# A change to a kernel

A Trainium2 kernel in Tile. Each change is traced through the code before it is run; then its result is given, and at the end why.

## The inputs

From the reference program:

~~~python
D_MODEL = 1024
BATCH = 1
SEQ = 512
DEPTH = 1
D_RNN = D_MODEL
RNN_HEADS = 8
RNN_HEAD_DIM = D_RNN // RNN_HEADS
RNN_CONV_WIDTH = 4
RGLRU_C = 8.0
D_CONV = D_MODEL
CONF_KERNEL = 31
D_FF = ((8 * D_MODEL // 3 + 127) // 128) * 128
N_BRANCH = 2
N_SUBLAYER = 3
FFN_RES_WEIGHT = 0.5
DEEPNORM_ALPHA = (2.0 * DEPTH) ** 0.25
DEEPNORM_BETA = (8.0 * DEPTH) ** -0.25
LN_EPS = 1e-5
IN_SPLITS = (D_RNN, 2 * D_RNN, 2 * D_RNN + 2 * D_CONV, 2 * D_RNN + 2 * D_CONV + D_MODEL)
D_IN = 2 * D_RNN + 2 * D_CONV + N_BRANCH * D_MODEL
kernel_name = "hybrid_rglru_conformer_deepnorm_adaln"
_first_inputs = setup_inputs
_narrow_inputs = setup_inputs
~~~

The reference program's inputs, by name, type and shape:

~~~text
x: float32 [1, 512, 1024]
c: float32 [1, 1024]
ada_w: float32 [1024, 9216]
ada_b: float32 [9216]
ffn1_w_gate: float32 [1024, 2816]
ffn1_w_up: float32 [1024, 2816]
ffn1_w_down: float32 [2816, 1024]
ln1_g: float32 [1024]
ln1_b: float32 [1024]
w_in: float32 [1024, 6144]
rnn_conv_w: float32 [4, 1024]
rnn_conv_b: float32 [1024]
rglru_w_r: float32 [8, 128, 128]
rglru_b_r: float32 [1024]
rglru_w_i: float32 [8, 128, 128]
rglru_b_i: float32 [1024]
rglru_lambda: float32 [1024]
rnn_w_proj: float32 [1024, 1024]
conf_dw_w: float32 [31, 1024]
conf_dw_b: float32 [1024]
conf_ln_g: float32 [1024]
conf_ln_b: float32 [1024]
conf_w_proj: float32 [1024, 1024]
mix_w_out: float32 [1024, 1024]
ln2_g: float32 [1024]
ln2_b: float32 [1024]
ffn2_w_gate: float32 [1024, 2816]
ffn2_w_up: float32 [1024, 2816]
ffn2_w_down: float32 [2816, 1024]
ln3_g: float32 [1024]
ln3_b: float32 [1024]
~~~

## The kernel

This version passes the check below. Parts that the changes do not touch are left out, as marked.

~~~python
from contextlib import ExitStack
import numpy as np
import concourse.bacc as bacc
import concourse.bass as bass
import concourse.tile as tile
from concourse import mybir
from concourse.bass_utils import run_bass_kernel_spmd
F32 = mybir.dt.float32
F32R = mybir.dt.float32r
AF = mybir.ActivationFunctionType
ALU = mybir.AluOpType
P = 128
T = 512
HT = 256
D = 1024
KC = D // P
ALPHA = 2.0 ** 0.25
EPS = 1e-5
NTAP = 31
PARTS = [(0, 8), (8, 6), (14, 8)]
NPAIR = 14
NSPLIT = 6
TAP = 0.66
LC_MEAN, LC_SUMS = 7, 2
HALVES = (slice(0, HT), slice(HT, T))
FULL = slice(0, T)
_VECS = [
    ("ada_b", 9), ("ln1_g", 1), ("ln1_b", 1), ("rnn_conv_w", 4), ("rnn_conv_b", 1),
    ("rglru_b_r", 1), ("rglru_b_i", 1), ("rglru_lambda", 1),
    ("conf_dw_w", NTAP), ("conf_dw_b", 1), ("conf_ln_g", 1), ("conf_ln_b", 1),
    ("ln2_g", 1), ("ln2_b", 1), ("ln3_g", 1), ("ln3_b", 1),
]
_OFF = {}
_n = 0
for _name, _rows in _VECS:
    _OFF[_name] = _n
    _n += _rows * KC
NFIRST = _OFF["ln1_g"]
IDENT0 = _n
NPRM = _n + P
SH1, SC1, G1, SH2, SC2, G2, SH3, SC3, G3 = range(9)
ADA = [(m, k) for m in (G1, SC2, SH2, G2, SC3, SH3, G3) for k in range(KC)]
STRASSEN = (1024, 1024, 1024, 512)
HI_AHEAD, LO_AHEAD = 4, 3
class Body:
    def __init__(self, ctx, tc, d, stream):
        self.tc, self.nc, self.d = tc, tc.nc, d
        nc = self.nc
        pool = lambda name, bufs, **kw: ctx.enter_context(tc.tile_pool(name=name, bufs=bufs, **kw))
        self.const = pool("const", 1)
        self.pairs = pool("pairs", NPAIR)
        self.rawp = pool("raw", 2)
        self.hip = pool("whi", NSPLIT)
        self.lop = pool("wlo", NSPLIT)
        self.tiny = pool("tiny", 2)
        psum = bass.MemoryType.PSUM
        self.mmp = pool("mm", 6, space=psum)
        self.stp = pool("st", 2, space=psum)
        c = lambda name, shape, dt=F32: self.const.tile(shape, dt, name=name)
        self.sc = self.pair("silu_c")
        self.row = self.pair("row")[0:1]
        nc.sync.dma_start(out=self.row, in_=d["c"].rearrange("p (a b) -> p a b", a=2))
        self.prm = c("prm", [P, NPRM])
        self.ident = self.prm[:, IDENT0 : IDENT0 + P]
        self.ones = c("ones", [P, P])
        nc.vector.memset(self.ones, 1.0)
        self.inv_d = c("inv_d", [P, P])
        nc.vector.memset(self.inv_d, 1.0 / D)
        self.inv_2c = c("inv_2c", [P, P], F32R)
# ... lines 70 to 76 left out
        self.U = c("Uh", [P, KC, T], F32R), c("Ul", [P, KC, T], F32R)
        self.H = c("Hh", [P, KC, T], F32R), c("Hl", [P, KC, T], F32R)
        self.slabs = stream
        self.units = [(s, o, n) for s, (_, widths) in enumerate(stream) for o, n in _offsets(widths)]
        self.raws, self.his, self.los = [], [], []
        self.sums = {}
        self.cur = 0
        self.time = 0
        self.due = {}
        self.back = []
        self.budget = 0.0
        self.credit = 0.0
        self.lo_engine = nc.vector
        self.quick = []
        self.waiting, self.active = [], []
        self.active_from, self.last_step, self.steps = {}, {}, 0
        self.done, self.after, self.ending = [], {}, {}
        self.CV = [None] * 4
    def vec(self, name, row=0):
        o = _OFF[name] + row * KC
        return self.prm[:, o : o + KC]
    def col(self, name, k, row=0):
        o = _OFF[name] + row * KC + k
        return self.prm[:, o : o + 1]
    def modv(self, j):
        return self.mod[:, j * KC : (j + 1) * KC]
    def new_drv(self):
        i = self.ndrv
        self.ndrv += 1
        return self.drv[:, i * KC : (i + 1) * KC]
    def pair(self, name):
        return self.pairs.tile([P, 2, T], F32, tag="p", name=name)
    def bank(self, name):
        return self.mmp.tile([P, T], F32, tag="mm", name=name)
    def stat(self, name):
        return self.stp.tile([P, T], F32, tag="st", name=name)
    def hi(self, out, src):
        self.nc.scalar.copy(out=out, in_=src)
    def lo(self, out, src, hi, engine=None):
        (engine or self.nc.vector).tensor_tensor(out=out, in0=src, in1=hi.bitcast(F32), op=ALU.subtract)
    def defer(self, slots, fn):
        self.due.setdefault(self.time + slots, []).append(fn)
    def slot(self):
        self.time += 1
        for fn in self.due.pop(self.time, ()):
            fn()
        self.hi_to(self.cur + HI_AHEAD)
        self.lo_to(self.cur + LO_AHEAD)
        if self.is_strassen(self.cur + HI_AHEAD + 1):
            self.source(self.cur + HI_AHEAD + 1)
        self.checkpoint()
    def checkpoint(self):
        quick, self.quick = self.quick, []
        for n, fn in quick:
            if n:
                self.quick.append((n - 1, fn))
            else:
                fn()
        self.background()
    def later(self, cost, fn):
        self.back.append((cost, fn))
    def until(self, condition):
        self.back.append((None, condition))
    def background(self):
        self.credit = min(self.credit, 0.0) + self.budget / 2
        while self.credit > 0 and self.conv_step():
            pass
        if self.waiting or self.active:
            return
        while self.back and self.credit > 0:
            cost, fn = self.back[0]
            if cost is None and not fn():
                return
            self.back.pop(0)
            if cost is not None:
                self.credit -= cost
                fn()
    def drain(self):
        while self.back or self.due or self.waiting or self.active or self.quick:
            self.budget = 1e9
            self.checkpoint()
            self.time += 1
            for fn in self.due.pop(self.time, ()):
                fn()
        self.budget = 0.0
    def load_to(self, s):
        while len(self.raws) <= min(s, len(self.slabs) - 1):
            j = len(self.raws)
            src, widths = self.slabs[j]
            raw = self.rawp.tile([P, 2048], F32, tag="raw", name=f"raw{j}")
            if widths is STRASSEN:
                self.nc.sync.dma_start(out=raw, in_=src)
                self.sums[j] = [None, None]
            else:
                self.nc.sync.dma_start(out=raw[:, : sum(widths)], in_=src)
            self.raws.append(raw)
    def is_strassen(self, i):
        return i < len(self.units) and self.slabs[self.units[i][0]][1] is STRASSEN
    def sums_to(self, s, half):
        self.load_to(s)
        v = self.nc.vector
        a11, a12, a21, a22 = (self.raws[s][:, q * T : (q + 1) * T] for q in range(4))
        if self.sums[s][half] is not None:
            return
        t = self.sums[s][half] = self.pair(f"sum{s}_{half}")
        if half == 0:
            v.tensor_tensor(out=t[:, 0, :], in0=a21, in1=a22, op=ALU.add)
            v.tensor_tensor(out=t[:, 1, :], in0=t[:, 0, :], in1=a11, op=ALU.subtract)
        else:
            v.tensor_tensor(out=t[:, 0, :], in0=a11, in1=a21, op=ALU.subtract)
            v.tensor_tensor(out=t[:, 1, :], in0=a12, in1=self.sums[s][0][:, 1, :], op=ALU.subtract)
    def source(self, i):
        s, o, n = self.units[i]
        if not self.is_strassen(i):
            return self.raws[s][:, o : o + n]
        if o == 0:
            return self.raws[s][:, :n]
        if o == 3072:
            return self.raws[s][:, 3 * T :]
        self.sums_to(s, o // 1024 - 1)
        return self.sums[s][o // 1024 - 1].rearrange("p a b -> p (a b)")
    def hi_to(self, i):
        while len(self.his) <= min(i, len(self.units) - 1):
            j = len(self.his)
            s, o, n = self.units[j]
            self.load_to(s + 1)
            t = self.hip.tile([P, 1024], F32R, tag="hi", name=f"whi{j}")
            self.hi(t[:, :n], self.source(j))
            self.his.append(t)
    def lo_to(self, i):
        self.hi_to(i)
        while len(self.los) <= min(i, len(self.units) - 1):
            j = len(self.los)
            s, o, n = self.units[j]
            t = self.lop.tile([P, 1024], F32R, tag="lo", name=f"wlo{j}")
            self.lo(t[:, :n], self.source(j), self.his[j][:, :n], self.lo_engine)
            self.los.append(t)
    def unit(self):
        self.slot()
        return self.take()
    def take(self):
        i = self.cur
        self.cur += 1
        self.lo_to(i)
        return self.his[i], self.los[i]
    def mm(self, ps, w, x, first, last, more=False):
        t = self.nc.tensor
        t.matmul(ps, lhsT=w[0], rhs=x[0], start=first, stop=False, skip_group_check=more)
        t.matmul(ps, lhsT=w[0], rhs=x[1], start=False, stop=False, skip_group_check=more)
        t.matmul(ps, lhsT=w[1], rhs=x[0], start=False, stop=last, skip_group_check=more)
    def chunk_mm(self, ps, w, x, k, n, cols=FULL):
        b = slice(k * P, (k + 1) * P)
        self.mm(ps[:, cols], (w[0][:, b], w[1][:, b]), (x[0][:, k, cols], x[1][:, k, cols]), k == 0, k == n - 1)
    def group(self, ps, w, x, n=KC, cols=FULL):
        for k in range(n):
            if k == n // 2 and cols is FULL:
                self.checkpoint()
            self.chunk_mm(ps, w, x, k, n, cols)
    def forms(self, at, gg=None, bb=None):
        v, X = self.nc.vector, self.X
        f, self.T4 = {}, {}
        def quadrant(p, h):
            t = f[p, h] = self.pair(f"q{p}{h}").rearrange("p a (b c) -> p (a b) c", b=2)
            if gg is None:
                hi, lo = (x[:, p::2, HALVES[h]] for x in self.U)
                v.tensor_tensor(out=t, in0=hi.bitcast(F32), in1=lo.bitcast(F32), op=ALU.add)
                return
            for m in range(4):
                k = 2 * m + p
                x, a, b = X[:, k, HALVES[h]], gg[:, k : k + 1], bb[:, k : k + 1]
                if p == h:
                    v.tensor_scalar(out=t[:, m, :], in0=x, scalar1=a, scalar2=b, op0=ALU.mult, op1=ALU.add)
                else:
                    self.nc.scalar.activation(out=t[:, m, :], in_=x, func=AF.Identity, scale=a, bias=b)
        def split(n, src):
            hi, lo = (self.pair(f"T{n}{x}").bitcast(F32R).rearrange("p a (b c) -> p (a b) c", b=2) for x in "hl")
            self.T4[n] = hi, lo
            self.hi(hi, src)
            return lambda: self.lo(lo, src, hi)
        def sub(out, a, b):
            v.tensor_tensor(out=out, in0=a, in1=b, op=ALU.subtract)
        lows = {}
        def one():
            sub(f[0, 0], f[0, 1], f[0, 0])
            quadrant(1, 1)
        def two():
            lows[1] = split(1, f[0, 0])
            quadrant(1, 0)
            sub(f[0, 1], f[1, 1], f[0, 1])
            sub(f[1, 1], f[1, 1], f[0, 0])
        def three():
            lows[2] = split(2, f[1, 1])
            lows[3] = split(3, f[0, 1])
            lows[1]()
            sub(f[1, 0], f[1, 0], f[1, 1])
        def four():
            lows[4] = split(4, f[1, 0])
            lows[2]()
            lows[3]()
        quadrant(0, 1)
        quadrant(0, 0)
        for n, fn in enumerate((one, two, three, four, lambda: lows[4]())):
            self.defer(at + n, fn)
    def tick(self):
        self.time += 1
        for fn in self.due.pop(self.time, ()):
            fn()
    def strassen(self, j, before, lead):
# ... lines 285 to 288 left out
        u, w = self.his[i : i + 4], self.los[i : i + 4]
        b, c, a = (self.bank(n)[:, :HT] for n in ("sb", "sc", "sa"))
        t = self.pair(f"sn{j}")
        p1, d1, p5, d2 = t[:, 0, :HT], t[:, 0, HT:], t[:, 1, :HT], t[:, 1, HT:]
        def quad(p, h):
            return [(self.U[0][:, 2 * k + p, HALVES[h]], self.U[1][:, 2 * k + p, HALVES[h]]) for k in range(4)]
        def form(n):
            return [(self.T4[n][0][:, k, :], self.T4[n][1][:, k, :]) for k in range(4)]
        def product(ps, q, half, x, first=False):
            for k in range(4):
                o = slice(half * T + k * P, half * T + (k + 1) * P)
                self.mm(ps, (u[q][:, o], w[q][:, o]), x[k], first and k == 0, k == 3, not first)
        def ahead(n, lo=False):
            if i + 4 + n < len(self.units):
                (self.lo_to if lo else self.hi_to)(i + 4 + n)
        def sums(half):
            if self.is_strassen(i + 4):
                self.sums_to(self.units[i + 4][0], half)
        before = [lambda: None] * (4 - len(before)) + list(before)
        self.tick()
        product(b, 0, 0, quad(0, 0), first=True)
        lead()
        sums(0)
        ahead(0)
        product(c, 1, 0, form(1), first=True)
        s.copy(out=p1, in_=b)
        before.pop(0)()
        ahead(0, True)
        product(b, 1, 1, form(2))
        s.copy(out=p5, in_=c)
        before.pop(0)()
        sums(1)
        product(a, 0, 1, quad(1, 0), first=True)
        s.copy(out=d1, in_=b)
        ahead(1)
        before.pop(0)()
        self.tick()
        product(b, 2, 0, form(3))
        v.tensor_tensor(out=p1, in0=a, in1=p1, op=ALU.add)
        ahead(1, True)
        product(c, 2, 1, quad(1, 1))
        s.copy(out=d2, in_=b)
        before.pop(0)()
        ahead(2)
        product(b, 3, 0, form(4))
        v.tensor_tensor(out=d2, in0=p5, in1=d2, op=ALU.add)
        v.tensor_tensor(out=d1, in0=c, in1=d1, op=ALU.add)
        ahead(2, True)
        ahead(3)
        ahead(3, True)
        h = t[:, 0, :]
        hi = self.H[0][:, j, :]
        def silu():
            s.activation(out=h, in_=h, func=AF.Silu)
        def mult():
            v.tensor_tensor(out=p1, in0=b, in1=p1, op=ALU.mult)
            v.tensor_tensor(out=d1, in0=d2, in1=d1, op=ALU.mult)
        return silu, mult, lambda: self.hi(hi, h), lambda: self.lo(self.H[1][:, j, :], h, hi)
    def ada_sum(self, raw, j):
        self.nc.vector.scalar_tensor_tensor(out=raw, in0=raw, scalar=1.0, in1=self.sc, op0=ALU.mult, op1=ALU.mult,
                                            accum_out=self.mod[:, j : j + 1])
    def ada_queue(self):
        raws = []
        def load():
            if len(raws) < len(ADA):
                m, k = ADA[len(raws)]
                raws.append(self.pair(f"ada{m}_{k}").rearrange("p a b -> p (a b)"))
                self.nc.sync.dma_start(out=raws[-1], in_=self.d["ada"][m, k])
        def step(i):
            m, k = ADA[i]
            self.ada_sum(raws[i], m * KC + k)
            load()
            if k == 0 and i:
                bias(ADA[i - 1][0])
        def bias(m):
            self.nc.vector.tensor_tensor(out=self.modv(m), in0=self.modv(m), in1=self.vec("ada_b", m), op=ALU.add)
        for _ in range(4):
            load()
        for i in range(len(ADA)):
            self.later(1.14, lambda i=i: step(i))
        self.later(0.0, lambda: bias(ADA[-1][0]))
    def gate_col(self, g, weight):
        v = self.new_drv()
        self.nc.vector.tensor_scalar(out=v, in0=self.modv(g), scalar1=1.0, scalar2=weight, op0=ALU.add, op1=ALU.mult)
        return v
    def affine_cols(self, g, b, sc, sh):
        v = self.nc.vector
        gg, bb, ag, ab = (self.new_drv() for _ in range(4))
        v.scalar_tensor_tensor(out=gg, in0=self.modv(sc), scalar=1.0, in1=self.vec(g), op0=ALU.add, op1=ALU.mult)
        v.scalar_tensor_tensor(out=bb, in0=self.modv(sc), scalar=1.0, in1=self.vec(b), op0=ALU.add, op1=ALU.mult)
        v.tensor_tensor(out=bb, in0=bb, in1=self.modv(sh), op=ALU.add)
        v.tensor_scalar(out=ag, in0=self.vec(g), scalar1=ALPHA, scalar2=None, op0=ALU.mult)
        v.tensor_scalar(out=ab, in0=self.vec(b), scalar1=ALPHA, scalar2=None, op0=ALU.mult)
        return gg, bb, ag, ab
    def scale_residual(self, ag, ab, at=0):
        def one(m):
            x = self.X[:, m, :]
            self.nc.gpsimd.tensor_scalar(out=x, in0=x, scalar1=ag[:, m : m + 1], scalar2=ab[:, m : m + 1],
                                         op0=ALU.mult, op1=ALU.add)
        for m in range(KC):
            self.defer(at + m + 1, lambda m=m: one(m))
    def token_means(self, ps, srcs, n):
        nb = n // P
        for j, src in enumerate(srcs):
            for i in range(nb):
                self.nc.tensor.matmul(ps[:, j * nb + i : j * nb + i + 1], lhsT=src[:, i * P : (i + 1) * P],
                                      rhs=self.inv_d[:, 0:1], start=True, stop=True)
    def deviation(self, nm, sq, mean):
        v = self.nc.vector
        nb = sq.shape[1]
        tl = lambda n: self.tiny.tile([P, nb], F32, tag=n, name=f"{nm}_{n}")
        va, y = tl("va"), tl("y")
        if mean is None:
            v.tensor_scalar(out=va, in0=sq, scalar1=EPS, scalar2=None, op0=ALU.add)
        else:
            w = tl("w")
            v.tensor_copy(out=w, in_=mean)
            v.tensor_tensor(out=w, in0=w, in1=w, op=ALU.mult)
            v.tensor_tensor(out=va, in0=sq, in1=w, op=ALU.subtract)
            v.tensor_scalar(out=va, in0=va, scalar1=0.0, scalar2=EPS, op0=ALU.max, op1=ALU.add)
        self.nc.gpsimd.tensor_tensor(out=y, in0=va, in1=self.half[:, :nb], op=ALU.pow)
        return y
    def diagonals(self, nm, y, scalar=False):
        nb = y.shape[1]
        dg = self.pair(f"{nm}_dg")[:, 0, :].rearrange("p (a b) -> p a b", a=4)[:, :nb, :]
        if scalar:
            for i in range(nb):
                self.nc.scalar.mul(out=dg[:, i, :], in_=self.ident, mul=y[:, i : i + 1])
            return dg
        self.nc.vector.tensor_tensor(out=dg, in0=self.ident.unsqueeze(1).broadcast_to([P, nb, P]),
                        in1=y.unsqueeze(2).broadcast_to([P, nb, P]), op=ALU.mult)
        return dg
    @staticmethod
    def over(row, n):
        return row.unsqueeze(1).broadcast_to([P, n, row.shape[1]])
    def tail(self, name, x, g, cuts):
        nc, X = self.nc, self.X
# ... lines 426 to 431 left out
        class Tail:
            def product(self_, h, i):
                self.group(banks[i], units[i], x, KC, cuts[h])
            def residual(self_, h, i):
                c, m = cuts[h], 4 + i
                v.scalar_tensor_tensor(out=X[:, m, c], in0=banks[i][:, c], scalar=g[:, m : m + 1], in1=X[:, m, c],
                                       op0=ALU.mult, op1=ALU.add)
            def square(self_, h, p):
                sq = st[h][p] = self.pair(f"{name}_sq{h}{p}")[:, :, : size[h]]
                nc.scalar.activation(out=sq, in_=X[:, 2 * p : 2 * p + 2, cuts[h]], func=AF.Square)
            def sums(self_, h, p):
                c = cuts[h]
                v.tensor_tensor(out=s2[:, :, c], in0=s2[:, :, c], in1=X[:, 2 * p : 2 * p + 2, c], op=ALU.add)
                v.tensor_tensor(out=q2[:, :, c], in0=q2[:, :, c], in1=st[h][p], op=ALU.add)
            def combine(self_, h):
                c, n = cuts[h], size[h]
                t = st[h]["t"] = self.pair(f"{name}_sum{h}")
                v.tensor_tensor(out=t[:, 0, :n], in0=s2[:, 0, c], in1=s2[:, 1, c], op=ALU.add)
                v.tensor_tensor(out=t[:, 1, :n], in0=q2[:, 0, c], in1=q2[:, 1, c], op=ALU.add)
            def extend(self_, h, m):
                xs, n, t = X[:, m, cuts[h]], size[h], st[h]["t"]
                sq = self.pair(f"{name}_sq{h}{m}")[:, 0, :n]
                nc.scalar.activation(out=sq, in_=xs, func=AF.Square)
                v.tensor_tensor(out=t[:, 0, :n], in0=t[:, 0, :n], in1=xs, op=ALU.add)
                v.tensor_tensor(out=t[:, 1, :n], in0=t[:, 1, :n], in1=sq, op=ALU.add)
            def stats_before(self_, h):
                n, t, nb = size[h], st[h]["t"], size[h] // P
                st[h]["mu"] = self.stat(f"{name}_mean{h}")[:, :n]
                st[h]["rs"] = self.bank(f"{name}_rs{h}")[:, :n]
                tok = st[h]["tok"] = self.bank(f"{name}_tok{h}")
                self.token_means(tok, [t[:, 0, :], t[:, 1, :]], n)
                nc.tensor.matmul(st[h]["mu"], lhsT=self.inv_d, rhs=t[:, 0, :n], start=True, stop=False)
            def stats_last(self_, h, meanwhile):
                m, n, nb, tok = KC - 1, size[h], size[h] // P, st[h]["tok"]
                xs = X[:, m, cuts[h]]
                sq = self.pair(f"{name}_sq{h}{m}")[:, 0, :n]
                nc.scalar.activation(out=sq, in_=xs, func=AF.Square)
                tl = lambda n: self.tiny.tile([P, nb], F32, tag=n, name=f"{name}_{n}")
                em, eq = tl("em"), tl("eq")
                v.tensor_copy(out=em, in_=tok[:, 0:nb])
                v.tensor_scalar(out=eq, in0=tok[:, nb : 2 * nb], scalar1=EPS, scalar2=None, op0=ALU.add)
                meanwhile()
                w, va, y = tl("w"), tl("va"), tl("y")
# ... lines 475 to 479 left out
                for i in range(nb):
                    c = slice(i, i + 1)
                    v.tensor_scalar(out=va[:, c], in0=tok[:, 3 * nb + i : 3 * nb + i + 1], scalar1=w[:, c],
                                    scalar2=EPS, op0=ALU.add, op1=ALU.max)
                nc.gpsimd.tensor_tensor(out=y, in0=va, in1=self.half[:, :nb], op=ALU.pow)
                st[h]["y"] = y
            def share(self_, h):
                t = st[h]["mus"] = self.pair(f"{name}_mus{h}")[:, 0, : size[h]]
                nc.scalar.copy(out=t, in_=st[h]["mu"])
            def sub_pool(self_, h, p):
                xs = X[:, 2 * p : 2 * p + 2, cuts[h]]
                nc.gpsimd.tensor_tensor(out=xs, in0=xs, in1=self.over(st[h]["mus"], 2), op=ALU.subtract)
            def stats(self_, h):
                n, t = size[h], st[h]["t"]
                st[h]["mu"] = self.stat(f"{name}_mean{h}")[:, :n]
                st[h]["rs"] = self.bank(f"{name}_rs{h}")[:, :n]
                self.token_means(st[h]["rs"], [t[:, 0, :], t[:, 1, :]], n)
                nc.tensor.matmul(st[h]["mu"], lhsT=self.inv_d, rhs=t[:, 0, :n], start=True, stop=True)
            def power(self_, h):
                nb, ps = size[h] // P, st[h]["rs"]
                st[h]["y"] = self.deviation(f"{name}{h}", ps[:, nb : 2 * nb], ps[:, 0:nb])
            def diagonal(self_, h):
                st[h]["dg"] = self.diagonals(f"{name}{h}", st[h]["y"], scalar=True)
            def broadcast(self_, h):
                nc.tensor.matmul(st[h]["rs"], lhsT=self.ones, rhs=st[h]["dg"], start=True, stop=True)
            def sub(self_, h, p):
                xs = X[:, 2 * p : 2 * p + 2, cuts[h]]
                v.tensor_tensor(out=xs, in0=xs, in1=self.over(st[h]["mu"], 2), op=ALU.subtract)
            def mul_pool(self_, h, p):
                r = self.pair(f"{name}_rss{h}")[:, 0, : size[h]]
                v.tensor_copy(out=r, in_=st[h]["rs"])
                xs = X[:, 2 * p : 2 * p + 2, cuts[h]]
                nc.gpsimd.tensor_tensor(out=xs, in0=xs, in1=self.over(r, 2), op=ALU.mult)
            def mul(self_, h, p):
                xs = X[:, 2 * p : 2 * p + 2, cuts[h]]
                v.tensor_tensor(out=xs, in0=xs, in1=self.over(st[h]["rs"], 2), op=ALU.mult)
        return Tail()
    def boundary(self, name, x, g, cc):
        nc, X, U = self.nc, self.X, self.U
        gg, bb = cc[:2]
        t = self.tail(name, x, g, HALVES)
        fs = {}
        def scaled(out, h, m):
            k = slice(m, m + 1)
            nc.scalar.activation(out=out, in_=X[:, m, HALVES[h]], func=AF.Identity, scale=gg[:, k], bias=bb[:, k])
        def hi(h, p):
            for m in (2 * p, 2 * p + 1):
                scaled(U[0][:, m, HALVES[h]], h, m)
        def full(h, p, fast=False):
            f = fs[h, p] = self.pair(f"{name}_uf{h}{p}")[:, :, :HT]
            for j in range(2):
                m = 2 * p + j
                if fast:
                    k = slice(m, m + 1)
                    nc.vector.tensor_scalar(out=f[:, j, :], in0=X[:, m, HALVES[h]], scalar1=gg[:, k], scalar2=bb[:, k],
                                            op0=ALU.mult, op1=ALU.add)
                else:
                    scaled(f[:, j, :], h, m)
        def lo(h, p):
            pr = slice(2 * p, 2 * p + 2)
            self.lo(U[1][:, pr, HALVES[h]], fs[h, p], U[0][:, pr, HALVES[h]])
        def head(h, *ks):
            for k in ks:
                for b, w in zip(hb, units):
                    self.chunk_mm(b, w, U, k, KC, HALVES[h])
# ... lines 545 to 631 left out
    def finish(self, name, x, g):
        nc, X = self.nc, self.X
        v = nc.vector
        t = self.tail(name, x, g, HALVES)
        def out(h, p, engines):
            for m, e in zip((2 * p, 2 * p + 1), engines):
                xs, a, b = X[:, m, HALVES[h]], self.col("ln3_g", m), self.col("ln3_b", m)
                if e is nc.scalar:
                    e.activation(out=xs, in_=xs, func=AF.Identity, scale=a, bias=b)
                else:
                    e.tensor_scalar(out=xs, in0=xs, scalar1=a, scalar2=b, op0=ALU.mult, op1=ALU.add)
            ms = slice(2 * p, 2 * p + 2)
            nc.sync.dma_start(out=self.d["out"][:, ms, HALVES[h]], in_=X[:, ms, HALVES[h]])
        act, pool = nc.scalar, nc.gpsimd
        for i in range(4):
            t.product(0, i)
# ... lines 648 to 696 left out
    def ln_front(self, name, x, g):
# ... lines 698 to 718 left out
        q1 = self.pair(name + "_q1")
        nc.scalar.activation(out=q, in_=X[:, 0:2, :], func=AF.Square)
        nc.scalar.activation(out=q1, in_=X[:, 2:4, :], func=AF.Square)
        v.tensor_tensor(out=s, in0=X[:, 0:2, :], in1=X[:, 2:4, :], op=ALU.add)
        v.tensor_tensor(out=q, in0=q, in1=q1, op=ALU.add)
    def swiglu(self, pg, pu, j):
        h = self.swiglu_begin(pg, j)
        return lambda: self.swiglu_end(h, pu, j)
    def swiglu_begin(self, pg, j):
        h = self.pair(f"h{j}")[:, 0, :]
        self.nc.scalar.activation(out=h, in_=pg, func=AF.Silu)
        return h
    def swiglu_steps(self, h, pu, j):
        hi = self.H[0][:, j, :]
        return (lambda: self.nc.vector.tensor_tensor(out=h, in0=pu, in1=h, op=ALU.mult), lambda: self.hi(hi, h),
                lambda: self.lo(self.H[1][:, j, :], h, hi))
    def swiglu_end(self, h, pu, j):
        mult, hi, lo = self.swiglu_steps(h, pu, j)
        mult()
        hi()
        self.defer(1, lo)
    def ffn(self, name, first, gcol, forms=None):
        nc, X = self.nc, self.X
        for p, (f0, nf) in enumerate(PARTS):
            left, lead = (), lambda: None
            for f in range(f0, f0 + nf):
                if f < first:
                    continue
                if self.is_strassen(self.cur):
                    left, lead = self.strassen(f - f0, left, lead), lambda: None
                    continue
                pg, pu = self.bank("g"), self.bank("u")
                self.group(pg, self.unit(), self.U)
                h = self.swiglu_begin(pg, f - f0)
                self.group(pu, self.unit(), self.U)
                if self.is_strassen(self.cur):
                    lead, *left = self.swiglu_steps(h, pu, f - f0)
                else:
                    self.swiglu_end(h, pu, f - f0)
            for fn in left:
                fn()
            if p + 1 == forms:
                self.forms(1)
            if p == 0:
                g = gcol()
            if p == len(PARTS) - 1:
                self.ln_front(name, self.H, g)
                return g
            for m in range(KC):
                ps = self.bank("y")
                self.group(ps, self.unit(), self.H, nf)
                nc.vector.scalar_tensor_tensor(out=X[:, m, :], in0=ps, scalar=g[:, m : m + 1], in1=X[:, m, :],
                                               op0=ALU.mult, op1=ALU.add)
    def startup(self):
        nc, X = self.nc, self.X
        v = nc.vector
        ps = [self.bank(f"st{i}") for i in range(6)] + [self.stat(f"st{i}") for i in range(2)]
        ada, raws, w, uf = {}, {}, {}, {}
        def load_ada(k, m):
            r = ada[k, m] = self.pair(f"ada{m}_{k}").rearrange("p a b -> p (a b)")
            nc.sync.dma_start(out=r, in_=self.d["ada"][m, k])
        def load_x(k):
            nc.sync.dma_start(out=X[:, k, :], in_=self.d["xT"][k])
        def load_w(k, c0=0, c1=2 * T):
            if k % 2 == 0 and c0 == 0:
                raws[k // 2] = self.rawp.tile([P, 2048], F32, tag="raw", name=f"straw{k}")
            r = raws[k // 2][:, k % 2 * 1024 : (k % 2 + 1) * 1024]
            nc.sync.dma_start(out=r[:, c0:c1], in_=self.d["start"][k, :, c0:c1])
            if c1 < 2 * T:
                return
            w[k] = (self.hip.tile([P, 1024], F32R, tag="hi", name=f"sthi{k}"),
                    self.lop.tile([P, 1024], F32R, tag="lo", name=f"stlo{k}"), r)
        def total(k, m):
            j = m * KC + k
            self.ada_sum(ada.pop((k, m)), j)
            c, b = self.mod[:, j : j + 1], self.col("ada_b", k, m)
            if m == SC1:
                v.scalar_tensor_tensor(out=c, in0=c, scalar=1.0, in1=b, op0=ALU.add, op1=ALU.add)
            else:
                v.tensor_tensor(out=c, in0=c, in1=b, op=ALU.add)
        def scaled(k):
            s, h = (self.mod[:, m * KC + k : m * KC + k + 1] for m in (SC1, SH1))
            uf[k] = self.pair(f"uf{k}")[:, 0, :]
            for o in (self.U[0][:, k, :], uf[k]):
                nc.scalar.activation(out=o, in_=X[:, k, :], func=AF.Identity, scale=s, bias=h)
        def low(k):
            self.lo(self.U[1][:, k, :], uf.pop(k), self.U[0][:, k, :])
        def mm(k, a, b, banks=range(8)):
            for i in banks:
                nc.tensor.matmul(ps[i], lhsT=w[k][a][:, i * P : (i + 1) * P], rhs=self.U[b][:, k, :],
                                 start=k == 0 and (a, b) == (0, 0), stop=k == KC - 1 and (a, b) == (1, 0))
        def load(k):
            load_ada(k, SC1)
            load_ada(k, SH1)
            load_x(k)
            load_w(k)
        load_ada(0, SC1)
        load_ada(0, SH1)
        nc.sync.dma_start(out=self.prm[:, :NFIRST], in_=self.d["prm"][:, :NFIRST])
        load_x(0)
        load_w(0, 0, T)
# ... lines 820 to 824 left out
        for i in range(2):
            nc.tensor.matmul(ps[i], lhsT=self.ones[0:1, :], rhs=self.row[:, i, :], start=True, stop=True)
            nc.scalar.activation(out=self.sc[:, i, :], in_=ps[i], func=AF.Silu)
        self.sc = self.sc.rearrange("p a b -> p (a b)")
        for _ in range(5):
            nc.tensor.matmul(ps[7], lhsT=self.ones, rhs=warm, start=True, stop=True)
        total(0, SC1)
        total(0, SH1)
        hi, lo, raw = w[0]
# ... lines 834 to 837 left out
        for k in range(KC):
            n = k + 1
            if k + 2 < KC:
                load(k + 2)
            if k and n < KC:
                total(n, SC1)
            low(k)
# ... lines 845 to 852 left out
            if n < KC:
                mm(k, 0, 1)
                mm(k, 1, 0)
            else:
                self.lo_to(1)
                for i in range(4):
                    mm(k, 0, 1, (i, 4 + i))
                    mm(k, 1, 0, (i, 4 + i))
        nc.sync.dma_start(out=self.prm[:, NFIRST:], in_=self.d["prm"][:, NFIRST:])
        ends = [self.swiglu(ps[i], ps[4 + i], i) for i in range(4)]
        for e in ends:
            e()
        for m in range(KC):
            self.defer(m + 1, lambda m=m: nc.gpsimd.tensor_scalar(
                out=X[:, m, :], in0=X[:, m, :], scalar1=ALPHA, scalar2=None, op0=ALU.mult))
    def conv(self, c, glu):
        self.waiting.append((c, glu))
    def conv_begin(self):
        c, glu = self.waiting.pop(0)
        acc = self.stat(f"cv{c}")
        self.nc.scalar.activation(out=acc, in_=glu, func=AF.Identity, scale=self.col("conf_dw_w", c, NTAP - 1),
                                  bias=self.col("conf_dw_b", c))
        self.active.append([c, glu, acc, 0])
        self.active_from[c] = self.steps + 4
    def conv_step(self):
        while self.waiting and len(self.active) < 2:
            self.conv_begin()
        if not self.active:
            return False
        self.steps += 1
        if self.steps in self.after:
            self.after.pop(self.steps)()
        a = self.ending.pop(self.steps, None)
        if a in self.active:
            self.conv_end(a)
            while self.waiting and len(self.active) < 2:
                self.conv_begin()
        live = [a for a in self.active if a[3] < NTAP - 1]
# ... lines 891 to 905 left out
    def conv_end(self, a):
        c, _, acc, _ = a
        self.nc.scalar.copy(out=self.conv_out(c), in_=acc)
        self.active.remove(a)
        self.done.append(c)
        p = c // 2
        if {2 * p, 2 * p + 1} <= set(self.done) and p < 3:
            self.after[self.steps + 3] = lambda: self.conv_sum(p)
    def conv_out(self, c):
        p = c // 2
        if self.CV[p] is None:
            self.CV[p] = self.pair(f"CV{p}")
        return self.CV[p][:, c % 2, :]
    def conv_sum(self, p):
        v, CV = self.nc.vector, self.CV
        if p == 1:
            self.lc_sum = self.pair("lc_sum")
        if p:
            v.tensor_tensor(out=self.lc_sum, in0=CV[0] if p == 1 else self.lc_sum, in1=CV[p], op=ALU.add)
            self.credit -= 1.14
# ... lines 926 to 929 left out
        def fold(t):
            v.tensor_tensor(out=t[:, 0, :], in0=t[:, 0, :], in1=t[:, 1, :], op=ALU.add)
        def mean():
            st["mu"] = self.stat("lc_mu")
            nc.tensor.matmul(st["mu"], lhsT=self.inv_d, rhs=self.lc_sum[:, 0, :], start=True, stop=True)
# ... lines 935 to 938 left out
        def centre(p):
            self.lo_engine = v
            v.tensor_tensor(out=CV[p], in0=CV[p], in1=self.over(st["mu"], 2), op=ALU.subtract)
        def square(p):
            st[f"q{p}"] = self.pair(f"lc_q{p}")
            nc.scalar.activation(out=st[f"q{p}"], in_=CV[p], func=AF.Square)
        def gather(p):
            v.tensor_tensor(out=st["q0"], in0=st["q0"], in1=st[f"q{p}"], op=ALU.add)
# ... lines 947 to 955 left out
        def sums():
            st["tok"] = self.stat("lc_tok")
            self.token_means(st["tok"], [st["q0"][:, 0, :]], T)
        self.later(0.0, lambda: self.quick.append((LC_SUMS, sums)))
        self.until(lambda: "tok" in st)
        def dev():
            st["dg"] = self.diagonals("lc", self.deviation("lc", st["tok"][:, 0:4], None))
            def bc():
                st["rs"] = self.stat("lc_rs")
                nc.tensor.matmul(st["rs"], lhsT=self.ones, rhs=st["dg"], start=True, stop=True)
            self.quick.append((1, bc))
        self.later(1.6, dev)
        self.until(lambda: "rs" in st)
        def scale(p):
            v.tensor_tensor(out=CV[p], in0=CV[p], in1=self.over(st["rs"], 2), op=ALU.mult)
        def silu(p):
            for j in range(2):
                m = 2 * p + j
                x = CV[p][:, j, :]
                nc.scalar.activation(out=x, in_=x, func=AF.Silu, scale=self.col("conf_ln_g", m), bias=self.col("conf_ln_b", m))
        def split(p):
            hi = self.U[0][:, 2 * p : 2 * p + 2, :]
            self.hi(hi, CV[p])
            return lambda: self.lo(self.U[1][:, 2 * p : 2 * p + 2, :], CV[p], hi)
# ... lines 980 to 990 left out
    def softplus_cols(self):
        v, s = self.nc.vector, self.nc.scalar
        lam = self.vec("rglru_lambda")
        sp, nsp, e, z, z2, q = (self.new_drv() for _ in range(6))
        def begin():
            s.activation(out=e, in_=lam, func=AF.Abs)
            s.activation(out=e, in_=e, func=AF.Exp, scale=-1.0)
            v.memset(q, 1.0 / 17)
        def ratio():
            v.tensor_scalar(out=z2, in0=e, scalar1=2.0, scalar2=None, op0=ALU.add)
            v.reciprocal(out=z2, in_=z2)
            v.tensor_tensor(out=z, in0=e, in1=z2, op=ALU.mult)
            v.tensor_tensor(out=z2, in0=z, in1=z, op=ALU.mult)
        def term(n):
            v.tensor_tensor(out=q, in0=q, in1=z2, op=ALU.mult)
            v.tensor_scalar(out=q, in0=q, scalar1=1.0 / n, scalar2=None, op0=ALU.add)
        def end():
            v.scalar_tensor_tensor(out=q, in0=q, scalar=2.0, in1=z, op0=ALU.mult, op1=ALU.mult)
            v.tensor_scalar(out=z, in0=lam, scalar1=-1.0, scalar2=0.0, op0=ALU.mult, op1=ALU.max)
            v.tensor_tensor(out=q, in0=q, in1=z, op=ALU.add)
            v.tensor_scalar(out=sp, in0=q, scalar1=8.0, scalar2=None, op0=ALU.mult)
            v.tensor_scalar(out=nsp, in0=q, scalar1=-8.0, scalar2=None, op0=ALU.mult)
        self.later(1.0, begin)
        self.later(1.0, ratio)
        for n in range(15, 0, -2):
            self.later(0.5, lambda n=n: term(n))
        self.later(1.0, end)
        return sp, nsp
    def rglru(self, mp, xc, gg, rg, sp, nsp):
        nc = self.nc
        v, s = nc.vector, nc.scalar
        pr = slice(2 * mp, 2 * mp + 2)
        hi, lo = self.H[0][:, pr, :], self.H[1][:, pr, :]
        r, i_, th = self.pair(f"r{mp}"), self.pair(f"i{mp}"), self.pair(f"th{mp}")
        for j in range(2):
            m = 2 * mp + j
            for i, (b, t) in enumerate((("rglru_b_r", r), ("rglru_b_i", i_))):
                ps = self.bank("ri")
                w = slice((2 * i + j) * P, (2 * i + j + 1) * P)
                self.mm(ps, (rg[0][:, w], rg[1][:, w]), (hi[:, j, :], lo[:, j, :]), True, True)
                s.activation(out=t[:, j, :], in_=ps, func=AF.Sigmoid, bias=self.col(b, m))
        for j in range(2):
            m = 2 * mp + j
            s.activation(out=th[:, j, :], in_=r[:, j, :], func=AF.Tanh, scale=sp[:, m : m + 1])
        def gated():
            v.tensor_tensor(out=xc, in0=xc, in1=i_, op=ALU.mult)
        def decay():
            for j in range(2):
                m = 2 * mp + j
                s.activation(out=r[:, j, :], in_=r[:, j, :], func=AF.Exp, scale=nsp[:, m : m + 1])
            s.activation(out=i_, in_=r, func=AF.Square)
        def power():
            v.scalar_tensor_tensor(out=th, in0=i_, scalar=1.0, in1=th, op0=ALU.add, op1=ALU.mult)
        def root():
            s.activation(out=th, in_=th, func=AF.Sqrt)
            self.quick.append((1, scan))
        def scan():
            v.tensor_tensor(out=xc, in0=xc, in1=th, op=ALU.mult)
            for j in range(2):
                v.tensor_tensor_scan(out=i_[:, j, :], data0=r[:, j, :], data1=xc[:, j, :], initial=0.0,
                                     op0=ALU.mult, op1=ALU.add)
        def out():
            v.tensor_tensor(out=i_, in0=i_, in1=gg, op=ALU.mult)
        for n, fn in enumerate((gated, decay, power, root, out, lambda: self.hi(hi, i_), lambda: self.lo(lo, i_, hi))):
            self.defer(n + 1, fn)
    def mixer(self, hb, g, cols):
        nc = self.nc
        v, s = nc.vector, nc.scalar
        self.lo_engine = nc.gpsimd
        gl = {}
        def glu(c, pb=None, pa=None):
            if c % 2 == 0:
                gl[0] = self.pair(f"glu{c}")
            x = gl[0][:, c % 2, :]
            if pb is None:
                pb, pa = self.bank("cb"), self.bank("ca")
                self.group(pb, self.unit(), self.U)
            s.activation(out=x, in_=pb, func=AF.Sigmoid)
            if c > 1:
                self.group(pa, self.unit(), self.U)
            v.tensor_tensor(out=x, in0=pa, in1=x, op=ALU.mult)
            self.conv(c, x)
        self.budget = 4.4
        glu(0, hb[0], hb[1])
        glu(1, hb[2], hb[3])
# ... lines 1076 to 1078 left out
        glu(3)
        self.budget = 3.2
        for mp in range(4):
            xc, gg = self.pair(f"xc{mp}"), self.pair(f"gg{mp}")
            for j in range(2):
                m = 2 * mp + j
                ps = self.bank("xr")
                self.group(ps, self.unit(), self.U)
                x = xc[:, j, :]
                s.activation(out=x, in_=ps, func=AF.Identity, scale=self.col("rnn_conv_w", m, 3),
                             bias=self.col("rnn_conv_b", m))
                for tap in (2, 1, 0):
                    n = 3 - tap
# ... lines 1092 to 1098 left out
            glu(4 + mp)
            pg = [self.bank("gr") for _ in range(2)]
            for j in range(2):
                self.group(pg[j], self.unit(), self.U)
            for j in range(2):
                s.activation(out=gg[:, j, :], in_=pg[j], func=AF.Gelu_apprx_tanh)
            self.defer(2, lambda mp=mp, xc=xc, gg=gg, w=self.take(): self.rglru(mp, xc, gg, w, sp, nsp))
        gates_done = [False]
        self.conv_norm(lambda: gates_done[0])
        self.budget = 4.8
        both = []
        for name in ("ma", "sb"):
            gates = [self.pair(f"{name}{p}") for p in range(4)]
            both.append(gates)
            for m in range(KC):
                ps = self.bank("gate")
                self.group(ps, self.unit(), self.U)
                s.activation(out=gates[m // 2][:, m % 2, :], in_=ps, func=AF.Sigmoid)
        ma, sb = both
        gates_done[0] = True
        for m in range(KC):
            ps = self.bank("ya")
            self.group(ps, self.unit(), self.H)
            t = ma[m // 2][:, m % 2, :]
            v.tensor_tensor(out=t, in0=ps, in1=t, op=ALU.mult)
        self.drain()
        self.lo_engine = nc.vector
        for m in range(KC):
            ps = self.bank("yb")
            self.group(ps, self.unit(), self.U)
            t = sb[m // 2][:, m % 2, :]
            v.tensor_tensor(out=t, in0=ps, in1=t, op=ALU.mult)
            v.tensor_tensor(out=t, in0=t, in1=ma[m // 2][:, m % 2, :], op=ALU.add)
            hi = self.H[0][:, m, :]
            self.hi(hi, t)
            self.defer(1, lambda m=m, t=t, hi=hi: self.lo(self.H[1][:, m, :], t, hi))
        self.ln_front("l2", self.H, g)
    def run(self):
        nc, d, X = self.nc, self.d, self.X
        self.startup()
        self.ada_queue()
        self.softplus = self.softplus_cols()
        self.budget = 2.5
        g1 = self.ffn("l1", 4, lambda: self.gate_col(G1, 0.5), 2)
        self.drain()
        c2 = self.affine_cols("ln1_g", "ln1_b", SC2, SH2)
        hb = self.boundary("l1", self.H, g1, c2)
        g2 = self.gate_col(G2, 1.0)
        self.mixer(hb, g2, c2)
        c3 = self.affine_cols("ln2_g", "ln2_b", SC3, SH3)
        self.budget = 0.0
        hb = self.boundary("l2", self.H, g2, c3)
        self.forms(1, *c3[:2])
        ends = [self.swiglu(hb[2 * i], hb[2 * i + 1], i) for i in range(2)]
        for e in ends:
            e()
        self.scale_residual(*c3[2:], 4)
        g3 = self.ffn("l3", 2, lambda: self.gate_col(G3, 0.5))
        self.finish("l3", self.H, g3)
def _offsets(widths):
    return [(sum(widths[:i]), n) for i, n in enumerate(widths)]
def _unit(w, j, k0=0, kn=KC):
    a = w.reshape(-1, P, w.shape[1])[k0 : k0 + kn, :, j * P : (j + 1) * P]
    return a.transpose(1, 0, 2).reshape(P, -1)
def _layout(i):
    out = {}
    cols = [np.asarray(i[n], np.float32).reshape(-1, P).T for n, _ in _VECS]
    out["prm"] = np.concatenate(cols + [np.eye(P, dtype=np.float32)], axis=1)
    out["xT"] = i["x"][0].T.reshape(KC, P, T)
    out["c"] = i["c"].reshape(1, D)
    out["ada"] = i["ada_w"].T.reshape(9, KC, P, D)
    wide, six, rg, order = [], [], [], []
    def slab(*units):
        a = np.concatenate(units, axis=1)
        n = units[0].shape[1]
        to = six if n == 6 * P else wide
        order.append(("six" if n == 6 * P else "wide", len(to), [n] * len(units)))
        to.append(a)
    def both(w, k0=0, kn=KC, blocks=range(KC)):
        b = list(blocks)
        for j in range(0, len(b), 2):
            slab(_unit(w, b[j], k0, kn), _unit(w, b[j + 1], k0, kn))
    def ffn(n, first, seven=D):
        wg, wu, wd = (i[f"ffn{n}_w_{s}"] for s in ("gate", "up", "down"))
        for f0, nf in PARTS:
            for f in range(max(f0, first), f0 + nf):
                if f < seven:
                    slab(_unit(wg, f), _unit(wu, f))
                    continue
                a = [_unit(w, f).reshape(P, 4, 2, P) for w in (wg, wu)]
                order.append(("wide", len(wide), STRASSEN))
                wide.append(np.concatenate([x[:, :, q].reshape(P, T) for x in a for q in range(2)], axis=1))
            both(wd, f0, nf)
    wg, wu = i["ffn1_w_gate"], i["ffn1_w_up"]
    out["start"] = np.concatenate([wg[:, : 4 * P], wu[:, : 4 * P]], axis=1).reshape(KC, P, 8 * P)
    ffn(1, 4, PARTS[2][0])
    xr, gr, ca, cb, ga, gb = (i["w_in"][:, n * D : (n + 1) * D] for n in range(6))
    for c in range(4):
        slab(_unit(cb, c), _unit(ca, c))
    wr, wi = i["rglru_w_r"], i["rglru_w_i"]
    for mp in range(4):
        both(xr, blocks=(2 * mp, 2 * mp + 1))
        slab(_unit(cb, 4 + mp), _unit(ca, 4 + mp))
        both(gr, blocks=(2 * mp, 2 * mp + 1))
        order.append(("rg", mp, [4 * P]))
        rg.append(np.concatenate([w[2 * mp + j] for w in (wr, wi) for j in range(2)], axis=1))
    both(ga)
    both(gb)
    both(i["rnn_w_proj"])
    both(i["conf_w_proj"])
    both(i["mix_w_out"])
    ffn(2, 0, 4)
    out["wide"], out["six"], out["rg"] = np.stack(wide), np.stack(six), np.stack(rg)
    return {n: np.ascontiguousarray(a) for n, a in out.items()}, order
def kernel(**inputs):
    arrays, order = _layout({n: np.asarray(a) for n, a in inputs.items()})
    nc = bacc.Bacc("TRN2", target_bir_lowering=False, num_devices=1)
    d = {n: nc.dram_tensor(f"in_{n}", a.shape, mybir.dt.from_np(a.dtype), kind="ExternalInput").ap()
         for n, a in arrays.items()}
    d["out"] = nc.dram_tensor("out_y", (P, KC, T), F32, kind="ExternalOutput").ap()
    stream = [(d[n][j], widths) for n, j, widths in order]
    with tile.TileContext(nc) as tc, ExitStack() as ctx:
        with tc.manual_schedule():
            Body(ctx, tc, d, stream).run()
    r = run_bass_kernel_spmd(nc, [{f"in_{n}": a for n, a in arrays.items()}], core_ids=[0])
    return np.ascontiguousarray(r.results[0]["out_y"].transpose(2, 1, 0).reshape(1, T, D))
~~~

## The check

Each version is built for the chip and then run in the instruction-level simulator with its race detector on. The run must end, and the outputs must be finite and agree with the reference within bounds. A version can fail by a data race, a semaphore race, a deadlock, NaN or inf, wrong values, a read of memory that it has not written, or a refusal by the build. The simulator fills memory that was never written with NaN and refuses most reads of bytes that still belong to an earlier tile. Tile gives a tile its slot at its first write; tiles of one tag take their slots in the order in which the code first writes them, while other ready work may be reordered; a deadlock over slots is found when the kernel is built.

## Change 1, to the kernel above

~~~diff
--- before.py
+++ after.py
@@ -22,6 +22,7 @@
 NSPLIT = 6
 TAP = 0.66
 LC_MEAN, LC_SUMS = 7, 2
+SEVEN, SUMS = 0.6, (1.4, 2.2, 2.5)
 HALVES = (slice(0, HT), slice(HT, T))
 FULL = slice(0, T)
 _VECS = [
@@ -39,7 +40,7 @@
 IDENT0 = _n
 NPRM = _n + P
 SH1, SC1, G1, SH2, SC2, G2, SH3, SC3, G3 = range(9)
-ADA = [(m, k) for m in (G1, SC2, SH2, G2, SC3, SH3, G3) for k in range(KC)]
+ADA = [[(m, k) for m in ms for k in range(KC)] for ms in ((G1, SC2, SH2, G2), (SC3, SH3, G3))]
 STRASSEN = (1024, 1024, 1024, 512)
 HI_AHEAD, LO_AHEAD = 4, 3
 class Body:
@@ -249,7 +250,10 @@
                 else:
                     self.nc.scalar.activation(out=t[:, m, :], in_=x, func=AF.Identity, scale=a, bias=b)
         def split(n, src):
-            hi, lo = (self.pair(f"T{n}{x}").bitcast(F32R).rearrange("p a (b c) -> p (a b) c", b=2) for x in "hl")
+            if n == 1 and gg is None:
+                hi, lo = (x[:, 0::2, HALVES[1]] for x in self.U)
+            else:
+                hi, lo = (self.pair(f"T{n}{x}").bitcast(F32R).rearrange("p a (b c) -> p (a b) c", b=2) for x in "hl")
             self.T4[n] = hi, lo
             self.hi(hi, src)
             return lambda: self.lo(lo, src, hi)
@@ -318,6 +322,7 @@
         s.copy(out=p5, in_=c)
         before.pop(0)()
         sums(1)
+        self.background()
         product(a, 0, 1, quad(1, 0), first=True)
         s.copy(out=d1, in_=b)
         ahead(1)
@@ -336,6 +341,7 @@
         ahead(2, True)
         ahead(3)
         ahead(3, True)
+        self.background()
         h = t[:, 0, :]
         hi = self.H[0][:, j, :]
         def silu():
@@ -347,26 +353,25 @@
     def ada_sum(self, raw, j):
         self.nc.vector.scalar_tensor_tensor(out=raw, in0=raw, scalar=1.0, in1=self.sc, op0=ALU.mult, op1=ALU.mult,
                                             accum_out=self.mod[:, j : j + 1])
-    def ada_queue(self):
+    def ada_queue(self, blocks):
         raws = []
         def load():
-            if len(raws) < len(ADA):
-                m, k = ADA[len(raws)]
+            if len(raws) < len(blocks):
+                m, k = blocks[len(raws)]
                 raws.append(self.pair(f"ada{m}_{k}").rearrange("p a b -> p (a b)"))
-                self.nc.sync.dma_start(out=raws[-1], in_=self.d["ada"][m, k])
+                self.nc.gpsimd.dma_start(out=raws[-1], in_=self.d["ada"][m, k])
         def step(i):
-            m, k = ADA[i]
+            m, k = blocks[i]
             self.ada_sum(raws[i], m * KC + k)
             load()
-            if k == 0 and i:
-                bias(ADA[i - 1][0])
+            if k == KC - 1:
+                bias(m)
         def bias(m):
             self.nc.vector.tensor_tensor(out=self.modv(m), in0=self.modv(m), in1=self.vec("ada_b", m), op=ALU.add)
-        for _ in range(4):
+        for _ in range(3):
             load()
-        for i in range(len(ADA)):
+        for i in range(len(blocks)):
             self.later(1.14, lambda i=i: step(i))
-        self.later(0.0, lambda: bias(ADA[-1][0]))
     def gate_col(self, g, weight):
         v = self.new_drv()
         self.nc.vector.tensor_scalar(out=v, in0=self.modv(g), scalar1=1.0, scalar2=weight, op0=ALU.add, op1=ALU.mult)
@@ -745,6 +750,7 @@
                 if f < first:
                     continue
                 if self.is_strassen(self.cur):
+                    self.budget = SEVEN * bool(self.budget)
                     left, lead = self.strassen(f - f0, left, lead), lambda: None
                     continue
                 pg, pu = self.bank("g"), self.bank("u")
@@ -759,6 +765,8 @@
                 fn()
             if p + 1 == forms:
                 self.forms(1)
+            if self.budget:
+                self.budget = SUMS[p]
             if p == 0:
                 g = gcol()
             if p == len(PARTS) - 1:
@@ -1123,6 +1131,8 @@
             v.tensor_tensor(out=t, in0=ps, in1=t, op=ALU.mult)
         self.drain()
         self.lo_engine = nc.vector
+        self.ada_queue(ADA[1])
+        self.budget = 2.4
         for m in range(KC):
             ps = self.bank("yb")
             self.group(ps, self.unit(), self.U)
@@ -1136,15 +1146,16 @@
     def run(self):
         nc, d, X = self.nc, self.d, self.X
         self.startup()
-        self.ada_queue()
+        self.ada_queue(ADA[0])
         self.softplus = self.softplus_cols()
         self.budget = 2.5
-        g1 = self.ffn("l1", 4, lambda: self.gate_col(G1, 0.5), 2)
+        g1 = self.ffn("l1", 4, lambda: self.gate_col(G1, 0.5), 1)
         self.drain()
         c2 = self.affine_cols("ln1_g", "ln1_b", SC2, SH2)
         hb = self.boundary("l1", self.H, g1, c2)
         g2 = self.gate_col(G2, 1.0)
         self.mixer(hb, g2, c2)
+        self.drain()
         c3 = self.affine_cols("ln2_g", "ln2_b", SC3, SH3)
         self.budget = 0.0
         hb = self.boundary("l2", self.H, g2, c3)
@@ -1191,7 +1202,7 @@
             both(wd, f0, nf)
     wg, wu = i["ffn1_w_gate"], i["ffn1_w_up"]
     out["start"] = np.concatenate([wg[:, : 4 * P], wu[:, : 4 * P]], axis=1).reshape(KC, P, 8 * P)
-    ffn(1, 4, PARTS[2][0])
+    ffn(1, 4, PARTS[1][0])
     xr, gr, ca, cb, ga, gb = (i["w_in"][:, n * D : (n + 1) * D] for n in range(6))
     for c in range(4):
         slab(_unit(cb, c), _unit(ca, c))
~~~

### Trace

1. Hunks, in the diff's order.
- `SEVEN, SUMS`: budget constants. `ADA` becomes two lists: 32 blocks (G1, SC2, SH2, G2) and 24 blocks (SC3, SH3, G3).
- `split`: for n == 1 without `gg`, T1 goes into `U[0]`/`U[1]` at `[:, 0::2, HALVES[1]]`, not into two tiles of tag "p".
- `strassen`: two calls of `self.background()`.
- `ada_queue(blocks)`: DMA on the gpsimd queue, 3 loads ahead instead of 4 (tag "p"), bias at `k == KC - 1`.
- `ffn`: budgets; `forms` now after part 0 for l1.
- `mixer`: after `self.drain()`, `ada_queue(ADA[1])` and budget 2.4. `run`: ADA[0] at the start, a drain after the mixer.
- `_layout`: Strassen slabs for ffn1 from f = 8.

2. Slab order. `_layout` calls `ffn(1, 4, 8)`: f = 4..7 are plain gate/up slabs, f = 8..21 are STRASSEN. The kernel chooses by `is_strassen(self.cur)`, read from the same stream, so host and kernel agree. In part 1, nf = 6 and the down units stay 768 wide. Closed by `if f < seven` and `is_strassen`.

3. T1 inside U. Does a later product still need U's even chunks, second half? `quad` is called with (0,0), (1,0) and (1,1) only. The quadrant (0,1) is read into f[0,1] by `quadrant(0, 1)` when `forms` is called, and `two` writes T1's high part two ticks later. All plain gate/up groups of ffn1 precede `forms`, and parts 1 and 2 are Strassen throughout. The views are [P, 4, 256], the same shape as f[0,0]; `x[k]` picks [:, k, :]. Tile orders writes after earlier reads of the U tile. The boundary rewrites U afterwards. No fault here.

4. Modulation vectors. G1 needs 8 blocks at 1.14, or 9.1 of credit. Part 0 has 8 gate/up units at 2.5, or 20, before `gcol()`. Block 7 also runs the bias of G1. SC2, SH2 and G2 are finished by `self.drain()` before `affine_cols`. SC3, SH3 and G3 are queued in the mixer and drained by the new `self.drain()` before c3; `gate_col(G3)` comes later. So every mod column has a writer before its reader. DMA from gpsimd into SBUF is legal.

5. Tag "p" in ffn1 with Strassen. 14 slots. Held: silu_c 1, T2 to T4 as hi and lo 6, ada 3, the current and previous `sn` 2, the two sums of the next slab 2. The total is 14. At `forms` the peak is sc 1 + ada 3 + four f + T2, T3 4 = 12, then f[0,0] is let go and T4 adds 2, giving 13 plus a short-lived h. It fits, with nothing spare; parts of `strassen` are left out.

6. `self.sc`. It is `self.pair("silu_c")`, a tile of tag "p", and `ada_sum` reads it as `in1=self.sc`. Before the change all 56 blocks ran in ffn1 and the drain ended its life before the boundary. Now `ada_queue(ADA[1])` reads it after the mixer's own drain. So one of the 14 slots is held through the boundary and most of the mixer, while NPAIR stays 14. Does the mixer have that slot to spare?

7. Mixer holdings late on. `ma` takes four tiles and `sb` four, filled by `activation(out=gates[m // 2]...)`. The `ya` loop multiplies into ma in place, and both are next read in the `yb` loop, after the drain. So from the write of sb3 (gate unit 15) until yb, 8 slots are fixed. CV0 to CV3 hold 4 more until their `split` in the conv norm, which must finish before yb. That makes 12, and with silu_c 13.

8. What the conv norm adds. `square(p)` gets a fresh pair `lc_q{p}`; `gather(p)` adds q_p into q0. q0 lives from its square to `token_means`. While q1 is written, q0 is held, so two slots are needed beside 12: 14 without silu_c, 15 with it. Neither ma, sb nor CV can be released to help: their last readers (yb, and scale/silu/split of CV) come later than the gather.

9. Could the squares fall before sb3 is first written? Then gates would hold 7 and 7 + 4 + 2 + 1 = 14 would fit. `background` returns while `self.waiting or self.active`, so the norm waits for all eight convolutions. Each has NTAP - 1 = 30 taps; 8 x 30 = 240 taps at TAP = 0.66 is 158, plus about 3 of `conv_sum` at 1.14, near 162 (the charge per step lies in left-out lines of conv_step, so this rests on the constant's name). Credit: each unit has two checkpoints of budget/2. Four units at 4.4 give 17.6, four trips of six units at 3.2 give 76.8, sum 94.4. The remaining 67 at 4.8 a unit is about 14 gate units. Then the mean waits on LC_MEAN = 7 checkpoints, about 3.5 units, and centring follows. That is past gate unit 16, in the ya loop or the drain. So the squares meet all eight gate tiles.

10. Also on the way: after the last c of the pair 6, 7 has not ended but CV3 is written, there are four CV, the glu pair of 6/7, lc_sum, up to eight gates: 14 already, 15 with silu_c if sb3 is filled. This is a second place that depends on the exact moment.

11. What the shortage does. The write of q1 on ScalarE, or an earlier tile, needs a slot. With 14 taken by ma, sb, CV, silu_c and q0, the only candidates for release are: q0 after token_means, which needs the gather of q1; CV after the norm; ma and sb in yb after the norm; silu_c after the ADA[1] sums, which the code issues after the drain that includes the norm. Each release comes after the blocked write, a cycle. Tile gives slots in the code's order of first writes, so the ada tiles of tag "p" that the `ADA[1]` sums read, first written later, cannot get theirs before the blocked write. That is a slot deadlock found at the build.

12. Remaining places. ada pairs during yb: CV is free, so 8 + silu_c + 3 = 12 fits. `drain` ends with `budget = 0.0`, and `SEVEN * bool(self.budget)` keeps ffn3 at zero. Nothing else stands out.

13. Weighing. The extended life of `silu_c` against an unchanged pool of 14 slots is the fault to expect; the count needs 15 where q0 and q1 stand together. The remaining doubt is in the left-out lines of conv_norm and conv_step, which could place squares earlier. The forecast is a deadlock over slots of tag "p" in the mixer's convolution norm.

Verdict before the run: it deadlocks (chance of passing: 21 in 100).

### Result

The version deadlocked.

~~~text
DeadlockException: Deadlock detected!
Tile raw63_5834 (needed by I-5835, InstDMACopy from kernel.py::172) is waiting for a slot of tag 'raw' of pool 'raw' (bufs=2); all of that tag's slots are held by raw61_5692, raw62_5754.
Tile lc_q1_5779 (needed by I-5780, InstActivation from kernel.py::952) is waiting for a slot of tag 'p' of pool 'pairs' (bufs=14); all of that tag's slots are held by CV0_4244, CV1_4803, CV2_5273, CV3_5611, lc_q0_5764, ma0_5032, ma1_5033, ma2_5034, ma3_5035, sb0_5391, sb1_5392, sb2_5393, sb3_5394, silu_c_81.
If the tiles on a line above must be live at the same time, raise bufs= for their tag or give some of them another tag.
  line 1231, in kernel: with tile.TileContext(nc) as tc, ExitStack() as ctx:
~~~

## Trying a fix

Steps 6 to 8 and 11 found it. The message's second line shows `lc_q1_5779` at I-5780 needing a fifteenth "p" slot: four CV, eight gates, `lc_q0_5764` and `silu_c_81` hold `bufs=14`. The repair remakes silu(c) after the drain, so `silu_c` ends with `ADA[0]`.

~~~diff
--- before.py
+++ after.py
@@ -1132,4 +1132,15 @@
         self.drain()
         self.lo_engine = nc.vector
+        row, again, ready = self.pair("row2")[0:1], self.pair("silu_c2"), []
+        nc.gpsimd.dma_start(out=row, in_=self.d["c"].rearrange("p (a b) -> p a b", a=2))
+        def silu_c():
+            for i in range(2):
+                ps = self.bank("sc")
+                nc.tensor.matmul(ps, lhsT=self.ones[0:1, :], rhs=row[:, i, :], start=True, stop=True)
+                s.activation(out=again[:, i, :], in_=ps, func=AF.Silu)
+            self.sc = again.rearrange("p a b -> p (a b)")
+            ready.append(True)
+        self.defer(2, silu_c)
+        self.until(lambda: bool(ready))
         self.ada_queue(ADA[1])
         self.budget = 2.4
~~~

The convolution norm then needs eight gates, four CV, q0 and q1, exactly 14. After the drain the peak is eight gates, row2, silu_c2 and three ada tiles, 13. The `until` entry keeps every sum behind the new silu(c). The remaining risk is the left-out lines of `ln_front`, whose pairs meet ada tiles still queued, and a second fault past the blocked write; the free slots make both less likely. Chance of passing: 82 in 100.

The patched version passed the check.

The pass confirms that remaking silu(c) after the drain clears the slot shortage; the patched version was not run on a chip. The patch cures the fault and keeps the split queues. In the code's order `until` holds the `ADA[1]` sums until the second `yb` unit, and the load of `c`, two matmuls and two `Silu` calls are repeated. The left-out lines of `ln_front` stay unread, as do those of `conv_norm`, on which the count of 14 rests.

## Why change 1 failed

Slots of one tag are given at first write, in the order of the code; a release that needs a blocked first write, directly or through a later first write of the same tag, cannot serve it. The sums of `ADA[1]`, which would release `silu_c`, read ada tiles of tag "p" that the code first writes behind `lc_q1`. The first half comes from the checker's statement, and the refused build bears out the rest. Before the change one queue held all of `ADA`, and the `self.drain()` ahead of `boundary` put the last reader of `silu_c` before the mixer.

On a chip. The build stops while the instructions are being ordered, so no program exists and nothing reaches a chip.

The trace in hindsight. Steps 6 to 8 and 11 decided it, and they hold.

Step 5 is false in its peak at `forms`, which it puts at 12 and then 13; its 14 for the Strassen products agrees with the printed lines. The low tiles of T2, T3 and T4 are first written in `lows[2]()`, `lows[3]()` and `lows[4]()`. By then `lows[1]()` has been the last reader of `f[0, 0]`, and each of these calls is the last reader of its own source. In the code's order the peak with `silu_c` and three ada pairs is 11; the last h adds nothing to it, since its `lo` is issued at the first tick, before the peak. The conclusion that it fits stands.

Step 9 rested on left-out lines of `conv_step` and `conv_norm`; the message settles that the squares meet all eight gate tiles. Step 10's second shortage is not what the message shows, and the patched version no longer holds `silu_c` there.

To carry over. When a change moves a reader of a long-lived tile later, recount the tag's slots at every phase the tile now spans, and check whether each holder's release waits for the blocked first write, directly or through a later tile of the tag.
